# A change to a kernel

A Trainium2 kernel in raw Bass. Each change is traced through the code before it is run; then its result is given, and at the end why.

## The inputs

From the reference program:

~~~python
D_MODEL = 2048
BATCH = 1
SEQ = 256
DEPTH = 2
CHUNK = 64
N_MIXERS = 2
N_GDN_LAYERS = (DEPTH + 1) // 2
N_S5_LAYERS = DEPTH // 2
GDN_K_HEADS = 16
GDN_V_HEADS = 32
GDN_HEAD_K = 128
GDN_HEAD_V = 128
GDN_CONV = 4
GDN_KEY_DIM = GDN_K_HEADS * GDN_HEAD_K
GDN_VAL_DIM = GDN_V_HEADS * GDN_HEAD_V
GDN_CONV_DIM = 2 * GDN_KEY_DIM + GDN_VAL_DIM
GDN_PROJ_DIM = GDN_CONV_DIM + GDN_VAL_DIM + 2 * GDN_V_HEADS
S5_GROUP_CH = 16
S5_GROUPS = D_MODEL // S5_GROUP_CH
S5_STATE = 64
FF_DIM = 4 * D_MODEL
PLE_DIM = 256
NORM_EPS = 1e-6
L2_EPS = 1e-6
kernel_name = 'hybrid_gdn_s5_stream_encoder'
~~~

The reference program's inputs, by name, type and shape:

~~~text
x: float32 [1, 256, 2048]
p: float32 [2, 1, 256, 256]
norm_mix: float32 [2, 2048]
norm_mlp: float32 [2, 2048]
norm_ple: float32 [2, 2048]
norm_final: float32 [2048]
gdn_w_in: float32 [1, 2048, 12352]
gdn_conv_w: float32 [1, 4, 8192]
gdn_a_log: float32 [1, 32]
gdn_dt_bias: float32 [1, 32]
gdn_o_norm: float32 [1, 128]
gdn_w_out: float32 [1, 4096, 2048]
s5_w_in: float32 [1, 2048, 2048]
s5_lam_re: float32 [1, 128, 64]
s5_lam_im: float32 [1, 128, 64]
s5_log_step: float32 [1, 128]
s5_b_re: float32 [1, 128, 64, 16]
s5_b_im: float32 [1, 128, 64, 16]
s5_c_re: float32 [1, 128, 16, 64]
s5_c_im: float32 [1, 128, 16, 64]
s5_d: float32 [1, 2048]
s5_w_out: float32 [1, 2048, 4096]
mlp_w_up: float32 [2, 2048, 8192]
mlp_w_down: float32 [2, 8192, 2048]
ple_w_proj: float32 [2, 256, 2048]
ple_w_gate: float32 [2, 2048, 2048]
~~~

## The kernel

This version passes the check below. Parts that the changes do not touch are left out, as marked.

~~~python
import math
from contextlib import ExitStack
import concourse.bass as bass
from concourse import mybir
ALU = mybir.AluOpType
ACT = mybir.ActivationFunctionType
F32 = mybir.dt.float32
F32R = mybir.dt.float32r
def span(x, n):
    return slice(x, x + n) if isinstance(x, int) else bass.ds(x, n)
P = 128
NT = 256
D = 2048
KT = D // P
FF = 4 * D
KH = 16
QUARTERS = 4
QK = KT // QUARTERS
# ... lines 19 to 22 left out
V_MIX, V_MLP, V_PLE, V_FIN, V_D = 0, 32, 64, 96, 112
H_BETA, H_NGC, H_BHALF, H_BEXP, H_KD, H_COLS = 0, 4, 8, 12, 14, 16
GDN_CHUNKS = 6 * KH
# ... lines 26 to 39 left out
def trunk(nc, t, out):
    with ExitStack() as ctx:
        S = Sems(nc, ctx)
        def sb(name, shape, dt=F32, scope=ctx):
            return scope.enter_context(nc.sbuf_tensor(name, shape, dt))
        bank = [ctx.enter_context(nc.psum_tensor(f"bank{i}", [P, 512], F32)) for i in range(8)]
        acc = bank[0:2]
        A, B, C, Dk, E, F = bank[2:8]
# ... lines 48 to 126 left out
        pT = sb("pT", [P, 2, NT], F32, g2b)
# ... lines 128 to 165 left out
        w_in_d = t["gdn_w_in"][0].rearrange("(kt p) n -> p kt n", p=P)
        split4 = "(c kt p) n -> c p kt n"
        w_gout_d = t["gdn_w_out"][0].rearrange(split4, p=P, c=2)
        w_up_d = [t["mlp_w_up"][l].rearrange("(kt p) n -> p kt n", p=P) for l in range(2)]
        w_down_d = [t["mlp_w_down"][l].rearrange(split4, p=P, c=4) for l in range(2)]
        w_gate_d = [t["ple_w_gate"][l].rearrange("(kt p) n -> p kt n", p=P) for l in range(2)]
        w_pp_d = [t["ple_w_proj"][l].rearrange("(kt p) n -> p kt n", p=P) for l in range(2)]
        w_s5i_d = t["s5_w_in"][0].rearrange("(kt p) n -> p kt n", p=P)
        w_s5o_d = t["s5_w_out"][0].rearrange("(kt p) n -> p kt n", p=P)
        plan, n0, t0 = {}, GDN_CHUNKS, GDN_CHUNKS
        shapes = [("gout", 8, 4, 2)]
        for l in range(2):
            if l == 1:
                shapes += [("s5in", 4, 4, 4), ("s5out", 8, 4, 4)]
            for hf in range(2):
                shapes += [(f"up{l}{hf}", 8, 4, 4), (f"down{l}{hf}", 8, 4, 2)]
            shapes += [(f"ple{l}", 4, 4, 4)]
        for name, rounds, chunks, tiles in shapes:
            plan[name] = (n0, t0, rounds, chunks, tiles)
            n0 += rounds * chunks
            t0 += rounds * tiles
        N_CHUNKS = n0
# ... lines 188 to 201 left out
        def split_hi(eng, n, q, slot, landed, reused=True, par=None, later=0):
            if q == 0:
                eng.wait_ge(S(f"raw_landed{slot}"), 16 * landed)
            if reused:
                eng.wait_ge(S("weights_used"), 4 * n - 7 + q + later)
            c = slice(q * QK * P, (q + 1) * QK * P)
            eng.activation(w_hi[par][:, c], raw[slot][:, c], ACT.Copy).then_inc(S("hi_ready"), 1)
        def split_lo(eng, n, q, slot, par):
            eng.wait_ge(S("hi_ready"), 4 * n + q + 1)
            c = slice(q * QK * P, (q + 1) * QK * P)
            eng.tensor_tensor(w_lo[par][:, c], raw[slot][:, c], w_hi[par][:, c].bitcast(F32),
                              ALU.subtract).then_inc(S("lo_ready"), 1)
        def multiply(eng, n, q, par, tpar, rhs, k0=0, kend=KT, tile_free=None, last=False):
# ... lines 215 to 218 left out
            for i in range(QK):
                kt = q * QK + i
                w = slice(kt * P, (kt + 1) * P)
                eng.matmul(a[:, :], w_hi[par][:, w], rhs[:, k0 + kt, :], start=(k0 + kt == 0), stop=False)
                mm = eng.matmul(a[:, 0:NT], w_lo[par][:, w], rhs[:, k0 + kt, 0:NT], start=False,
                                stop=(k0 + kt == kend - 1))
            mm.then_inc(S("weights_used"), 1)
        def half_copy(eng, n_end, tau, par, first=False, later=0):
            eng.wait_ge(S("weights_used"), 4 * n_end + later)
# ... lines 228 to 233 left out
        def norm_feed_scalar(eng, k, tile, gain, updated):
# ... lines 235 to 238 left out
            if gain is not None:
                norm_hi(eng, tile, gain)
        def norm_hi(eng, tile, gain):
            eng.activation(act[:, span(tile, 1), 0:NT], h[:, span(tile, 1), :], ACT.Copy,
                           scale=vec[:, span(tile + gain, 1)]).then_inc(S("norm_hi"), 1)
        def norm_lo(eng, k, tile, gain):
            eng.wait_ge(S("norm_hi"), tile + (KT * k + 1))
            eng.scalar_tensor_tensor(act[:, span(tile, 1), NT:2 * NT], h[:, span(tile, 1), :], vec[:, span(tile + gain, 1)],
                                     act[:, span(tile, 1), 0:NT].bitcast(F32), ALU.mult, ALU.subtract).then_inc(S("act_ready"), 1)
# ... lines 248 to 263 left out
        def s5_rounds(eng, tile):
            for j in range(4):
                tile(0, j)
            with eng.Fori(1, 3) as i:
# ... lines 268 to 273 left out
        norm_of, h_done, upd = {}, {}, 0
        k = 0
        for name in plan:
            if name[:2] == "up" and name[3] == "0" or name[:3] == "ple" or name == "s5in":
                norm_of[name] = k
# ... lines 279 to 283 left out
        feeds = {"gout": (0, V_MLP), "down01": (1, V_PLE), "ple0": (2, None), "s5out": (3, V_MLP + 16),
                 "down11": (4, V_PLE + 16), "ple1": (5, None)}
        scaled_before, tiles_scaled = {}, 0
        for name in plan:
            scaled_before[name] = tiles_scaled
            if name[:2] == "up" or name[:3] == "ple":
                tiles_scaled += plan[name][2] * plan[name][4]
        gain_of = {"up00": V_MLP, "ple0": V_PLE, "s5in": V_MIX + 16, "up10": V_MLP + 16, "ple1": V_PLE + 16}
# ... lines 292 to 296 left out
        def s5_weights(eng, m):
            n0 = plan["s5in"][0]
# ... lines 299 to 303 left out
            load(eng, m % 4, src, 4 * (n0 + m) - 12)
        block = ctx.enter_context(nc.Block())
        @block.sync
        def _(sp):
# ... lines 308 to 317 left out
            with sp.Fori(0, KH - 1) as r:
# ... lines 319 to 365 left out
            def sub_loads(name, i, j):
                n0 = plan[name][0]
# ... lines 368 to 374 left out
                elif name[:3] == "ple":
                    l = int(name[3])
                    src = w_gate_d[l][:, :, col(512, j * P)]
                elif name == "s5in":
# ... lines 379 to 381 left out
                load(sp, j, src, i * 16 + (4 * (n0 + j) - (12 if name != "gout" else 8)))
                if name[:3] == "ple":
# ... lines 384 to 388 left out
            for name, (n0, t0, rounds, chunks, tiles) in plan.items():
                first = 0
                if name == "ple0":
# ... lines 392 to 397 left out
                if name == "s5in":
# ... lines 399 to 412 left out
                with sp.Fori(first, rounds) as i:
# ... lines 414 to 425 left out
        def _(pe):
            for name in ("sq_summed", "sq_summed"):
                pe.sem_inc(S(name), 1)
            def turn_x(src, again):
                for g in range(8):
                    bk = (C, Dk, E, F)[g % 4]
# ... lines 432 to 453 left out
            for kt in range(KT):
                mm = pe.matmul(A[:, :], ba_hl[:, kt, :, :].rearrange("p s n -> p (s n)"), act[:, kt, :], start=(kt == 0),
                               stop=(kt == KT - 1))
# ... lines 457 to 501 left out
            def core(r, s):
# ... lines 503 to 527 left out
                elif s == 4:
# ... lines 529 to 532 left out
                    for b in range(2):
                        mm = pe.transpose(E[:, b * P:(b + 1) * P], kq[:, 1, b, :], ident)
# ... lines 535 to 608 left out
                elif s == 16:
                    w("osq_ready")
                    pe.matmul(E[:, :], ones, osq[:, :, :].rearrange("p m q -> p (m q)"), start=True, stop=True).then_inc(S("osum_done"), 1)
# ... lines 612 to 622 left out
            with pe.Fori(0, KH - 1) as r:
                head(r, False)
            head(KH - 1, True)
            def turn_p(l):
                pe.wait_ge(S("p_in"), 16 * (l + 1))
                for e in range(2):
                    for b in range(2):
                        mm = pe.transpose(E[:, e * NT + b * P:e * NT + (b + 1) * P], pn[:, b, e * P:(e + 1) * P], ident)
                mm.then_inc(S("p_turned"), 1)
# ... lines 632 to 640 left out
                if not isinstance(v, int) or v:
                    pe.wait_ge(S("b_copied"), v)
                for a in range(2):
                    for ri in range(2):
                        mm = pe.transpose(C[:, (2 * a + ri) * P:(2 * a + ri + 1) * P],
                                          b_pow[:, a, ri, :, :].rearrange("p t q -> p (t q)"), ident)
                mm.then_inc(S("b_turned"), 1)
                pe.wait_ge(S("C_ready"), v + 1)
                if not isinstance(v, int) or v:
                    pe.wait_ge(S("k_copied"), v)
                for a in range(2):
                    for ri in range(2):
                        mm = pe.matmul(Dk[32 * a:32 * a + 32, 0:P], b_pow[:, a, ri, 0, :], c_pow[:, a, ri, 0:P],
                                       start=(ri == 0), stop=(ri == 1))
                mm.then_inc(S("k_done"), 1)
            def state_inputs(ct, i, j):
                pe.wait_ge(S(f"u_in{j}"), i * 64 + 64)
                pe.wait_ge(S(f"b_in{j % 2}"), i * 32 + 16 * (j // 2 + 1))
                if ahead(i, j, -2):
                    pe.wait_ge(S("rotated_in"), ct - 1)
                for a in range(4):
                    for ri in range(2):
                        mm = pe.matmul((A, B)[j % 2][:, (2 * a + ri) * 64:(2 * a + ri + 1) * 64], m_b[:, j % 2, a, ri, :],
                                       uf[:, j, a, :], start=True, stop=True)
                mm.then_inc(S("v_done"), 1)
            def outputs(ct, i, j):
                pe.wait_ge(S(f"c_in{j % 2}"), i * 160 + 80 * (j // 2 + 1))
                pe.wait_ge(S("x_ready"), ct + 1)
                if not isinstance(ct, int) or ct >= 2:
                    pe.wait_ge(S("z_ready"), ct - 1)
                for a in range(4):
                    dst = (C, Dk)[j % 2][:, a * 64:(a + 1) * 64]
                    later = (C, Dk)[j % 2][:, a * 64 + 1:(a + 1) * 64]
                    pe.matmul(dst, m_t[:, j % 2, a, :], uf[:, j, a, :], start=True, stop=False)
                    pe.matmul(later, m_c[:, j % 2, a, 0, :], x[:, j % 2, 0, a, 0:63], start=False, stop=False)
                    mm = pe.matmul(later, m_c[:, j % 2, a, 1, :], x[:, j % 2, 1, a, 0:63], start=False, stop=True)
                mm.then_inc(S("y_done"), 1)
            def by_channel(ct, j):
                pe.wait_ge(S("z_ready"), ct + 1)
                if not isinstance(ct, int) or ct >= 2:
                    pe.wait_ge(S("s5_lo"), ct)
                for t_ in range(4):
                    for a in range(4):
                        mm = pe.matmul((E, F)[j % 2][32 * a:32 * a + 32, t_ * 64:(t_ + 1) * 64], ident[:, 32 * t_:32 * t_ + 32],
                                       z5[:, j % 2, a * 64:(a + 1) * 64], start=True, stop=True)
                mm.then_inc(S("z_turned"), 1)
            def back_one(i, j):
                return (i, j - 1) if j else (i - 1, 3)
            def s5_out_early(c, q):
                n0, t0 = plan["s5out"][0:2]
                pe.wait_ge(S("s5_lo"), 1 + QK * (q + 1))
                multiply(pe, n0 + c, q, c, c, mid, tile_free=t0 + c - 1 if q == 0 else None)
            def s5_in_tile(i, j):
                n0, t0 = plan["s5in"][0:2]
                ct = i * 4 + j
                state_inputs(ct, i, j)
                for q in range(QUARTERS):
                    if ahead(i, j, 3):
                        multiply(pe, ct + (n0 + 3), q, (j + 1) % 2, (j + 1) % 2, act, tile_free=ct + (t0 + 2) if q == 0 else None)
                    elif q < 2:
                        s5_out_early(*((0, 0), (0, 1), (1, 0), (1, 1), (0, 2), (1, 2))[2 * (j - 1) + q])
                    if q == 0 and ahead(i, j, -1):
                        outputs(ct - 1, *back_one(i, j))
# ... lines 704 to 718 stand in the diff
                            multiply(pe, n0 + c, q, c % 2, c % 2, act, tile_free=t0 + c - 1 if q == 0 else None)
                    s5_rounds(pe, s5_in_tile)
                    outputs(KT - 1, 3, 3)
                    for ct in (KT - 2, KT - 1):
                        by_channel(ct, ct)
                    for c in range(2):
                        s5_out_early(c, 3)
                    continue
                def product_round(i):
                    for j in range(2 if name == "s5out" and isinstance(i, int) else 0, 4):
                        n = i * 4 + (n0 + j)
                        two = tiles == 2
                        tj = j // 2 if two else j
                        tau = i * tiles + (t0 + tj)
                        for q in range(QUARTERS):
                            if name in norm_of and j == 0 and isinstance(i, int):
                                pe.wait_ge(S("act_ready"), 1 + KT * norm_of[name] + QK * (q + 1))
                            if name == "gout" and j < 2 and isinstance(i, int):
                                pe.wait_ge(S("mid_lo"), 1 + KH // 2 * j + QK // 2 * (q + 1))
                            if name[:4] == "down" and j < 2 and isinstance(i, int):
                                pe.wait_ge(S("hidden_lo"), 1 + 32 * (2 * int(name[4]) + int(name[5])) + KT * j + QK * (q + 1))
# ... lines 740 to 746 stand in the diff
                        if name in unit_of and j == 3:
                            turn_b_and_kernel(i + unit_of[name])
                        if name == "ple0" and j == 0 and isinstance(i, int):
                            turn_p(0)
                            pe.wait_ge(S("pT_ready"), 1)
                            pe.wait_ge(S("b_copied"), UNITS)
                            pe.wait_ge(S("k_copied"), UNITS)
                        if name[:3] == "ple":
                            l = int(name[3])
                            ct = 4 * i + j
                            pe.wait_ge(S(f"wp_in{j % 2}"), 16 * (8 * l + 1 + j // 2) + 32 * i)
                            if l or j >= 2:
                                pe.wait_ge(S("proj_read"), 1 + 16 * l + 4 * i + j - 1)
                            else:
                                pe.wait_ge(S("proj_read"), 1 + 4 * i)
                            pe.matmul((C, Dk)[j % 2][:, 0:NT], wp[:, j % 2, 0, :], pT[:, 0, :], start=True, stop=False)
                            pe.matmul((C, Dk)[j % 2][:, 0:NT], wp[:, j % 2, 1, :], pT[:, 1, :], start=False,
                                      stop=True).then_inc(S("projected"), 1)
                product_round(0)
                with pe.Fori(1, rounds) as i:
                    product_round(i)
            norm_sum(pe, K_FINAL)
            for g in range(8):
                b, c4 = g % 2, g // 2
                pe.wait_ge(S("final_ready"), 4 * c4 + 4)
                if g >= 2:
                    pe.wait_ge(S("row_ready"), g - 1)
                for a in range(4):
                    mm = pe.transpose((A, B)[g % 2][:, a * P:(a + 1) * P], h[:, 4 * c4 + a, b * P:(b + 1) * P], ident)
                mm.then_inc(S("row_turned"), 1)
        @block.scalar
        def _(se):
            for name in ("o_log",):
                se.sem_inc(S(name), 1)
            link_n = [0]
            def link(ins):
                link_n[0] += 1
                ins.then_inc(S("scalar_setup"), 1)
                se.wait_ge(S("scalar_setup"), link_n[0])
                return ins
            def A_(dst, src, f=ACT.Copy, **kw):
                return se.activation(dst, src, f, **kw)
            params = [(rows[0:64, 3, :], t["s5_lam_re"][0].rearrange("(q g) p -> q (g p)", g=2), "lam_in"),
                      (rows[64:128, 3, :], t["s5_lam_im"][0].rearrange("(q g) p -> q (g p)", g=2), "lam_in"),
                      (ls2[0:64, 0:2], t["s5_log_step"][0].rearrange("(q g) -> q g", g=2), "lam_in"),
                      (eps[:, :], t["constants"][:, C_EPS:C_EPS + 1], "params_in"),
                      (rows[0:32, 0, :], t["norm_mix"].rearrange("l (k p) -> (l k) p", p=P), "params_in"),
                      (rows[32:64, 0, :], t["norm_mlp"].rearrange("l (k p) -> (l k) p", p=P), "params_in"),
                      (rows[64:96, 0, :], t["norm_ple"].rearrange("l (k p) -> (l k) p", p=P), "params_in"),
                      (rows[96:112, 0, :], t["norm_final"].rearrange("(k p) -> k p", p=P), "params_in"),
                      (rows[112:128, 0, :], t["s5_d"][0].rearrange("(k p) -> k p", p=P), "params_in")]
            for dst, src, name in params:
                se.dma_start(dst, src, allow_slow_non_contiguous=dst.shape[-1] == 1).then_inc(S(name), 16)
            se.wait_ge(S("vectors_turned"), 1)
            link(A_(cf[:, 0:2, :].rearrange("p a b -> p (a b)"), F[:, 0:P]))
            A_(cf[:, 2, :], F[:, P:P + 64], ACT.Exp).then_inc(S("vectors_ready"), 1)
            for b in range(2):
                se.wait_ge(S(("x_in", "x_in1")[b]), 16)
                mm = A_(h0[:, 8 * b:8 * b + 8, :].rearrange("p k n -> p (k n)"), xn[:, b, :], ACT.Square,
                        accum_out=stat[:, b:b + 1])
                mm.then_inc(S("x_squared"), 1)
            se.wait_ge(S("x_squared"), 2)
            se.wait_ge(S("params_in"), 16 * N_PARAMS)
# ... lines 810 to 815 left out
            for kt in range(KT):
                se.wait_ge(S("x_turned"), kt // 2 + 1)
                A_(act[:, kt, 0:NT], (C, Dk, E, F)[kt // 2 % 4][:, (kt % 2) * NT:(kt % 2 + 1) * NT],
                   scale=vec[:, V_MIX + kt:V_MIX + kt + 1]).then_inc(S("x_hi"), 1)
# ... lines 820 to 844 left out
            for g in range(8):
                se.wait_ge(S("x_turned"), 8 + g + 1)
                se.wait_ge(S("x_squared"), 2)
                A_(h0[:, 2 * g:2 * g + 2, :].rearrange("p k n -> p (k n)"), (C, Dk, E, F)[g % 4][:, :]).then_inc(S("h0_ready"), 1)
# ... lines 849 to 870 left out
            def o_lengths(r):
                se.wait_ge(S("osum_done"), r + 1)
                A_(fl(orn), E[:, :], ACT.Ln, scale=1.0 / (128 * 128), bias=eps[:, 0:1]).then_inc(S("o_log"), 1)
# ... lines 874 to 906 left out
            def core(r, s):
# ... lines 908 to 923 left out
                elif s == 4:
                    w("kv_turned", 2, 1)
                    for hd in range(2):
                        mm = A_(Kbe[:, hd, :], E[:, P:2 * P], scale=col(H_BEXP + hd))
                    mm.then_inc(S("sides_ready"), 1)
                    for hd in range(2):
                        mm = A_(kd[:, hd, :], E[:, 0:P], scale=col(H_KD + hd))
# ... lines 931 to 1023 left out
            with se.Fori(0, KH - 1) as r:
                head(r, False)
            head(KH - 1, True)
            def splits(i, name, j):
                n0, t0, rounds, chunks, tiles = plan[name]
                s = (j + 1) % 4
                n = i * 4 + (n0 + j + 1)
# ... lines 1031 to 1033 left out
                for q in range(QUARTERS):
                    split_hi(se, n, q, s, i + landed_before(n0 + j + 1), par=(j + 1) % 2,
                             later=q if first_out and j == 1 and q >= 2 else 0)
            def tile_post(name, i, j, tj):
                n0, t0, rounds, chunks, tiles = plan[name]
                tau = i * tiles + (t0 + tj)
                half_copy(se, i * 4 + (n0 + j + 1), tau, tj % 2, later=3 if name == "s5out" and isinstance(i, int) and j == 0 else 0)
# ... lines 1041 to 1044 left out
                elif name[:3] == "ple":
# ... lines 1046 to 1050 left out
                if name in feeds and (name != "s5out" or j % 2):
                    k, gain = feeds[name]
                    tile = i * 4 + j if name[:3] == "ple" else i * 2 + j // 2
# ... lines 1054 to 1066 left out
                se.dma_start(one_of(b_dram, v), b_out[:, :]).then_inc(S("b_saved"), 16)
            def kernel_out(v):
                se.wait_ge(S("K_ready"), v + 1)
                se.dma_start(k_dram[idx(v * 64, 64)], k_out[0:64, :]).then_inc(S("k_saved"), 16)
            def c_turned_out(v):
                se.wait_ge(S("c_turned"), v + 1)
                if not isinstance(v, int) or v:
                    se.wait_ge(S("c_saved"), v * 16)
                A_(c_pow[:, :, :, 0:32].rearrange("p a r q -> p r a q"),
                   A[:, 0:NT].rearrange("p (r q) -> p r q", r=2)[:, :, 0:64].rearrange("p r (a q) -> p r a q", a=2)
                   ).then_inc(S("c_copied"), 1)
            def rotations(v):
                se.wait_ge(S("turns_ready"), v + 1)
                if not isinstance(v, int) or v:
                    se.wait_ge(S("b_saved"), v * 32)
                fl2 = lambda a: a.rearrange("p a n -> p (a n)")
                A_(fl2(r_out[:, 0, :, :]), fl2(chunk_turns[:, :, :]), ACT.Abs).then_inc(S("turn_sized"), 1)
                A_(fl2(r_out[:, 1, :, :]), fl2(chunk_turns[:, :, :]), ACT.Sin, scale=TWO_PI)
                se.wait_ge(S("turn_sized"), v + 1)
                A_(fl2(r_out[:, 0, :, :]), fl2(r_out[:, 0, :, :]), ACT.Sin, scale=-TWO_PI,
                   bias=tcol[:, 5:6]).then_inc(S("rot_made"), 1)
                se.wait_ge(S("rot_made"), v + 1)
                se.dma_start(one_of(r_dram, v), r_out[:, :, :, :].rearrange("p s a n -> p s (a n)")).then_inc(S("b_saved"), 16)
            def s5_unit(i, name, j):
                v = i + unit_of[name]
                if j == 0 and (not isinstance(v, int) or v):
                    unit_out(v - 1)
                if j == 1:
                    c_turned_out(v)
                if j == 2:
                    rotations(v)
                    if not isinstance(v, int) or v:
                        kernel_out(v - 1)
            def gelu(step, ct, j):
                if step == 0:
                    se.wait_ge(S("y_done"), ct + 1)
                    if not isinstance(ct, int) or ct:
                        se.wait_ge(S("z_ready"), ct)
                    A_(gl[:, 0, :], (C, Dk)[j % 2][:, 0:NT], ACT.Square, scale=math.sqrt(0.044715)).then_inc(S("gelu_sq"), 1)
                elif step == 1:
                    se.wait_ge(S("gelu_arg"), ct + 1)
                    A_(gl[:, 0, :], gl[:, 1, :], ACT.Tanh, scale=math.sqrt(2 / math.pi)).then_inc(S("gelu_tanh"), 1)
            def s5_hi(ct, i, j):
                se.wait_ge(S("z_turned"), ct + 1)
                A_(mid[:, idx(ct), 0:NT].rearrange("p o (c t) -> p (o c) t", t=4), (E, F)[j % 2][:, 0:NT].rearrange("p (t c) -> p c t", t=4),
                   scale=0.5).then_inc(S("s5_hi"), 1)
            def back(i, j, d):
                return (i, j - d) if j >= d else (i - 1, j - d + 4)
            def s5_tile(i, j):
                n0, t0 = plan["s5in"][0:2]
                ct = i * 4 + j
                if ahead(i, j, 2):
                    half_copy(se, ct + (n0 + 3), ct + (t0 + 2), j % 2)
                if ct + 6 < KT + 4:
                    s5_weights(se, ct + 6)
                for q in range(QUARTERS):
                    if ahead(i, j, 2):
                        split_hi(se, ct + (n0 + 4), q, j, i + landed_before(n0 + j + 4), par=j % 2)
                    if q == 2 and ahead(i, j, -1):
                        gelu(0, ct - 1, (j + 3) % 4)
                if ahead(i, j, -1):
                    gelu(1, ct - 1, (j + 3) % 4)
                if ahead(i, j, -2):
# ... lines 1130 to 1144 stand in the diff
                            split_hi(se, n0 + c, q, c, landed_before(n0 + c), par=c % 2)
                        if c < 3:
                            half_copy(se, n0 + c, t0 + c - 1, c - 1)
                    for ct in range(KT):
                        s5_tile(ct // 4, ct % 4)
                    for step in range(2):
                        gelu(step, KT - 1, 3)
# ... lines 1152 to 1161 stand in the diff
                            se.wait_ge(S("p_turned"), 1)
                            A_(pT[:, :, :].rearrange("p e n -> p (e n)"), E[:, :]).then_inc(S("pT_ready"), 1)
                            unit_out(UNITS - 1)
                        if name == "ple0" and j == 2 and isinstance(i, int):
                            kernel_out(UNITS - 1)
                        if name in unit_of:
                            s5_unit(i, name, j)
                        if tiles == 4 or j % 2:
                            tile_post(name, i, j, j if tiles == 4 else j // 2)
                if name == "up00":
                    se.wait_ge(S("t_in"), 16)
# ... lines 1173 to 1178 stand in the diff
                        if j < 3:
                            splits(i, name, j)
                        if tiles == 4 or j % 2:
                            tile_post(name, i, j, j if tiles == 4 else j // 2)
            norm_root(se, K_FINAL)
            for g in range(8):
                se.wait_ge(S("row_turned"), g + 1)
                A_(row_out[g], (A, B)[g % 2][:, :]).then_inc(S("row_ready"), 1)
        @block.gpsimd
        def _(gp):
            if "s5in" not in plan:
                return
            gp.dma_start(tcol[:, :], t["constants"][:, C_PAR:C_PAR + 6]).then_inc(S("t_in"), 16)
            side = []
            for tap in range(4):
                side.append((rows[64 * (tap % 2):64 * (tap % 2) + 64, 1 + tap // 2, :],
                             t["gdn_conv_w"][0][tap].rearrange("(k p) -> k p", p=P)))
            side += [(ba_w.rearrange("p (k n) -> p k n", k=KT), w_in_d[:, :, 12288:12352]),
                     (abias[:, 0, :], t["gdn_a_log"].to_broadcast([P, 32])),
                     (abias[:, 1, :], t["gdn_dt_bias"].to_broadcast([P, 32])),
                     (masks[:, :, :], t["constants"][:, C_U:C_U + 640].rearrange("p (m q) -> p m q", m=5)),
                     (upper_half[:, :], t["constants"][:, C_HALF:C_HALF + P]),
                     (onorm[:, :], t["gdn_o_norm"].rearrange("l (p o) -> (l p) o", o=1))]
            assert len(side) == SIDE_PARAMS
            for dst, src in side:
                gp.dma_start(dst, src, allow_slow_non_contiguous=dst.shape[-1] == 1).then_inc(S("side_in"), 16)
            gp.wait_ge(S("gc_turned_out"), 1)
            gp.dma_start(gc_dram.rearrange("b i q -> (b i q)").rearrange("(k p) -> k p", p=P),
                         gcT[0:64, :]).then_inc(S("gc_saved"), 16)
            gp.wait_ge(S("gc_saved"), 16)
            gp.dma_start(gcr[:, :, :].rearrange("p (b h) q -> p b (h q)", b=2), gc_rows(0)).then_inc(S("gc_saved"), 16)
            gp.wait_ge(S("t_in"), 16)
            gp.wait_ge(S("setup_vectors"), 7)
            gp.wait_ge(S("mid_lo"), 1 + KH)
            gp.dma_start(chunk_no[:, :], t["constants"][:, C_T:C_T + 64]).then_inc(S("chunks_in"), 16)
            gp.wait_ge(S("chunks_in"), 16)
            TT = gp.tensor_tensor
            done = [0]
            def step(ins, v=0, first=0):
                ins.then_inc(S("pool_step"), 1)
                done[0] += 1
                gp.wait_ge(S("pool_step"), v * UNIT_STEPS + first + done[0])
            UNIT_STEPS = 16
            gp.memset(b_pow[:, :, :, :, :].rearrange("p a r t q -> p (a r t q)"), 0.0)
            gp.memset(k_out[:, :], 0.0)
            gp.memset(c_blk[:, :, :, :].rearrange("p e g q -> p (e g q)"), 0.0)
            TT(same_ch[0:64, 0:32], ident[0:64, 0:32], ident[0:64, 32:64], ALU.add)
            re = lambda k: powers[:, 0, k - 1, :]
            im = lambda k: powers[:, 1, k - 1, :]
            p0, p1, p2, p3 = (prod[:, k // 2, (k % 2) * 64:(k % 2) * 64 + 64] for k in range(4))
            gp.tensor_copy(re(1), s5v[:, 5, :])
            gp.tensor_copy(im(1), s5v[:, 6, :])
            TT(p3, s5v[:, 0, :], s5v[:, 0, :], ALU.mult)
            step(TT(s5v[:, 1:3, :], s5v[:, 1:3, :], s5v[:, 1:3, :], ALU.add))
            TT(s5v[:, 1:3, :], s5v[:, 1:3, :], s5v[:, 1:3, :], ALU.add)
            TT(s5v[:, 0, :], p3, p3, ALU.mult)
            TT(p0, re(1), re(1), ALU.mult)
            TT(p1, im(1), im(1), ALU.mult)
            step(TT(p2, re(1), im(1), ALU.mult))
            TT(re(2), p0, p1, ALU.subtract)
            step(TT(im(2), p2, p2, ALU.add))
            TT(p0, re(2), re(1), ALU.mult)
            step(TT(p1, im(2), im(1), ALU.mult))
# ... lines 1242 to 1328 left out
            with gp.Fori(1, UNITS) as v:
# ... lines 1330 to 1348 left out
            gp.wait_ge(S("h_updated"), 1 + h_done["ple0"])
# ... lines 1350 to 1353 left out
            gp.wait_ge(S("h_updated"), 1 + h_done["s5in"])
# ... lines 1355 to 1375 left out
        def _(ve):
# ... lines 1377 to 1415 left out
            for kt in range(KT):
                ve.wait_ge(S("x_hi"), 2 * (kt // 2) + 2)
                STT(act[:, kt, NT:2 * NT], (C, Dk, E, F)[kt // 2 % 4][:, (kt % 2) * NT:(kt % 2 + 1) * NT],
                    vec[:, V_MIX + kt:V_MIX + kt + 1], act[:, kt, 0:NT].bitcast(F32), ALU.mult,
# ... lines 1420 to 1651 left out
            with ve.Fori(0, KH - 1) as r:
# ... lines 1653 to 1658 left out
            def tile_post(name, i, j, tj):
                n0, t0, rounds, chunks, tiles = plan[name]
# ... lines 1661 to 1671 left out
                elif name[:3] == "ple":
# ... lines 1673 to 1700 left out
                if name in feeds and feeds[name][1] is not None and (name != "s5out" or j % 2):
                    norm_lo(ve, feeds[name][0], i * 2 + j // 2, feeds[name][1])
                    norm_add(ve, feeds[name][0], i * 2 + j // 2)
                if name[:3] == "ple" and not (isinstance(i, int) and i * 4 + j < 2):
# ... lines 1705 to 1712 left out
                        ve.wait_ge(S("z_turned"), ct - 1)
                    STT(z5[:, j % 2, :], gl[:, 0, :], 1.0, (C, Dk)[j % 2][:, 0:NT], ALU.add, ALU.mult).then_inc(S("z_ready"), 1)
            def s5_lo(ct, j):
                ve.wait_ge(S("s5_hi"), ct + 1)
                tok = lambda a: a.rearrange("p o (c t) -> p (o c) t", t=4)
                STT(tok(mid[:, idx(ct), NT:2 * NT]), (E, F)[j % 2][:, 0:NT].rearrange("p (t c) -> p c t", t=4), 0.5, tok(mid[:, idx(ct), 0:NT]).bitcast(F32), ALU.mult,
                    ALU.subtract).then_inc(S("s5_lo"), 1)
            def input_ready(ct, tau, par):
                sum_halves(ve, tau, par, summed[:, par, :])
                ve.wait_ge(S("acc_freed"), tau + 1)
                if not isinstance(ct, int) or ct >= 2:
                    ve.wait_ge(S("u_saved"), ct * 16 - 16)
                by_turn = lambda a: a.rearrange("p (c t) -> p t c", t=4)
                TT(u[:, par, :, :], by_turn(summed[:, par, :]), by_turn(rms[:, :]), ALU.mult).then_inc(S("u_ready"), 1)
            def s5_tile(i, j):
                n0, t0 = plan["s5in"][0:2]
                ct = i * 4 + j
                a = j % 2
                split = lambda q: split_lo(ve, ct + (n0 + 4), q, j, j % 2) if ahead(i, j, 2) else None
                cos, sin = (m_r[:, a, k, :, :].unsqueeze(2).to_broadcast([P, 4, 2, 64]) for k in range(2))
                if ahead(i, j, 2):
                    input_ready(ct + 2, ct + (t0 + 2), j % 2)
                split(0)
                ve.wait_ge(S("v_done"), ct + 1)
                ve.wait_ge(S(f"r_in{a}"), i * 64 + 32 * (j // 2 + 1))
                V = (A, B)[a][:, :].rearrange("p (a r c) -> p a r c", a=4, r=2)
                TT(in_cos[:, :, :, :], V, cos, ALU.mult)
                TT(in_sin[:, :, :, :], V, sin, ALU.mult).then_inc(S("rotated_in"), 1)
                split(1)
                ve.wait_ge(S("rotated_in"), ct + 1)
                if ahead(i, j, -1):
                    ve.wait_ge(S("st_read"), ct)
                TT(st[:, :, 0, :], in_cos[:, :, 0, :], in_sin[:, :, 1, :], ALU.add)
                TT(st[:, :, 1, :], in_cos[:, :, 1, :], in_sin[:, :, 0, :], ALU.subtract).then_inc(S("st_ready"), 1)
                split(2)
                ve.wait_ge(S("st_ready"), ct + 1)
                for pr in range(4):
                    decay = s5v[:, 0, idx(ct * 4 + pr)].to_broadcast([P, 64])
                    for e in range(2):
                        last = ve.tensor_tensor_scan(st[:, pr, e, :], decay, st[:, pr, e, :], 0.0, ALU.mult, ALU.add)
                last.then_inc(S("scanned"), 1)
                split(3)
                ve.wait_ge(S("scanned"), ct + 1)
                if ahead(i, j, -1):
                    ve.wait_ge(S("x_ready"), ct)
                TT(x_cos[:, :, :, :], st[:, :, :, :], cos, ALU.mult).then_inc(S("x_turned_by_cos"), 1)
                if ahead(i, j, -1):
                    gelu(0, ct - 1, (j + 3) % 4)
                    gelu(1, ct - 1, (j + 3) % 4)
                if ahead(i, j, -2):
                    s5_lo(ct - 2, (j + 2) % 4)
            def splits(i, name, j):
                n0 = plan[name][0]
                if name == "s5out" and isinstance(i, int) and j == 0:
                    return
                for q in range(QUARTERS):
                    split_lo(ve, i * 4 + (n0 + j + 1), q, (j + 1) % 4, (j + 1) % 2)
            for name, (n0, t0, rounds, chunks, tiles) in plan.items():
                last_phase = name == list(plan)[-1]
                if name == "gout":
                    ve.wait_ge(S("h_loaded"), 16)
                elif h_done[name]:
# ... lines 1775 to 1783 stand in the diff
                            split_lo(ve, n0 + c, q, c, c % 2)
                        if c < 3:
                            input_ready(c - 1, t0 + c - 1, c - 1)
                    s5_rounds(ve, s5_tile)
                    for step in range(2):
                        gelu(step, KT - 1, 3)
                    for j in (2, 3):
                        s5_lo(12 + j, j)
                    continue
# ... lines 1793 to 1805 stand in the diff
                            splits(rounds - 1, name, j)
                        if tiles == 4 or j % 2:
                            tile_post(name, rounds - 1, j, j if tiles == 4 else j // 2)
            norm_add(ve, K_FINAL, KT - 1)
            ve.wait_ge(S("h_updated"), 1 + H_FINAL)
            norm_scale(ve, K_FINAL)
            for kt in range(KT):
                STT(h[:, kt, :], h[:, kt, :], vec[:, V_FIN + kt:V_FIN + kt + 1], rms[:, :], ALU.mult,
                    ALU.mult).then_inc(S("final_ready"), 1)
_INS = ["x", "p", "norm_mix", "norm_mlp", "norm_ple", "norm_final", "gdn_w_in", "gdn_conv_w", "gdn_a_log",
        "gdn_dt_bias", "gdn_o_norm", "gdn_w_out", "s5_w_in", "s5_lam_re", "s5_lam_im", "s5_log_step", "s5_b_re",
        "s5_b_im", "s5_c_re", "s5_c_im", "s5_d", "s5_w_out", "mlp_w_up", "mlp_w_down", "ple_w_proj", "ple_w_gate"]
def _constants():
    import numpy as np
    i = np.arange(P)
    row, col = i[:, None], i[None, :]
    same = row // 64 == col // 64
    below = row > col
    s32, s16 = row // 32 == col // 32, row // 16 == col // 16
    parts = [row == col, np.ones((P, P)), (row <= col) & same, same, -1.0 * (below & s16), below & s32 & ~s16,
             below & same & ~s32, np.broadcast_to(row < 64, (P, P)), np.broadcast_to(row >= 64, (P, P)),
             np.broadcast_to(np.arange(NT), (P, NT))]
    odd = (row // 16) % 2
    parts += [1 - odd, odd, odd - 1, -odd, np.full((P, 1), MAGIC), np.full((P, 1), math.pi / 2), np.full((P, 1), EPS)]
    return np.ascontiguousarray(np.concatenate([np.asarray(a, np.float32) for a in parts], axis=1))
def kernel(**inputs):
    import numpy as _np
    import concourse.bacc as _bacc
    from concourse import mybir as _mybir
    from concourse.bass_utils import run_bass_kernel_spmd as _run
    nc = _bacc.Bacc("TRN2", target_bir_lowering=False, num_devices=1)
    arrays, tensors = {}, {}
    for name in _INS + ["constants"]:
        a = _constants() if name == "constants" else _np.ascontiguousarray(inputs[name])
        arrays[f"in_{name}_dram"] = a
        tensors[name] = nc.dram_tensor(f"in_{name}_dram", a.shape, _mybir.dt.from_np(a.dtype), kind="ExternalInput").ap()
    out = nc.dram_tensor("out_0_dram", (1, NT, D), _mybir.dt.float32, kind="ExternalOutput").ap()
    trunk(nc, tensors, out)
    r = _run(nc, [arrays], core_ids=[0])
    return r.results[0]["out_0_dram"]
~~~

## The check

Each version is built for the chip and then run in the instruction-level simulator with its race detector on. The run must end, and the outputs must be finite and agree with the reference within bounds. A version can fail by a data race, a semaphore race, a deadlock, NaN or inf, wrong values, a read of memory that it has not written, or a refusal by the build. The simulator fills memory that was never written with NaN and refuses most reads of bytes that still belong to an earlier tile.

## Change 1, to the kernel above

~~~diff
--- before.py
+++ after.py
@@ -704,15 +704,15 @@
                     if q == 1 and ahead(i, j, -2):
                         by_channel(ct - 2, j)
             for name, (n0, t0, rounds, chunks, tiles) in plan.items():
-                if name[:3] == "ple":
-                    if name == "ple1":
-                        turn_p(1)
-                        pe.wait_ge(S("pT_ready"), 2)
+                if name == "up10":
+                    turn_p(1)
+                if name == "ple1":
+                    pe.wait_ge(S("pT_ready"), 2)
                 if name == "s5in":
                     for q in range(QUARTERS):
                         pe.wait_ge(S("act_ready"), 1 + KT * norm_of[name] + QK * (q + 1))
                         multiply(pe, n0, q, 0, 0, act, tile_free=t0 - 1 if q == 0 else None)
-                        if q == 1:
+                        if q == 3:
                             norm_sum(pe, norm_of[name])
                     for c in (1, 2):
                         for q in range(QUARTERS):
@@ -740,7 +740,7 @@
                             multiply(pe, n, q, j % 2, tj % 2, act if tiles == 4 and name != "s5out" else mid,
                                      k0=KT * (j % 2) if two else 0, kend=2 * KT if two else KT,
                                      tile_free=tau - 1 if q == 0 and (not two or j % 2 == 0) else None)
-                            if q == 1 and name in norm_of and j == 0 and isinstance(i, int):
+                            if q == 3 and name in norm_of and j == 0 and isinstance(i, int):
                                 norm_sum(pe, norm_of[name])
                         if name in unit_of and j == 0:
                             turn_c(i + unit_of[name])
@@ -1130,15 +1130,12 @@
                     s5_hi(ct - 2, *back(i, j, 2))
             for name, (n0, t0, rounds, chunks, tiles) in plan.items():
                 last_phase = name == list(plan)[-1]
-                if name[:3] == "ple":
-                    l = int(name[3])
-                    if l:
-                        se.wait_ge(S("p_turned"), 2)
-                        A_(pT[:, :, :].rearrange("p e n -> p (e n)"), E[:, :]).then_inc(S("pT_ready"), 1)
+                if name == "up10":
+                    se.wait_ge(S("p_turned"), 2)
+                    A_(pT[:, :, :].rearrange("p e n -> p (e n)"), E[:, :]).then_inc(S("pT_ready"), 1)
                 if name == "s5in":
-                    with se.Fori(0, KT // 2) as i:
-                        for a in range(2):
-                            norm_hi(se, i * 2 + a, gain_of[name])
+                    for kt in range(12, KT):
+                        norm_hi(se, kt, gain_of[name])
                     norm_root(se, norm_of[name])
                     for c in (1, 2, 3):
                         for q in range(QUARTERS):
@@ -1152,10 +1149,15 @@
                     for j in (2, 3):
                         s5_hi(12 + j, 3, j)
                     continue
-                full = rounds - 1 if last_phase else rounds
+                full = rounds - 1 if last_phase or name == "ple0" else rounds
                 def product_round(i):
                     for j in range(4):
                         splits(i, name, j)
+                        if name == "ple0" and j == 3 and isinstance(i, int) and i:
+                            for q in range(3):
+                                se.wait_ge(S("weights_used"), 4 * (n0 + KT - 1) + q + 1)
+                                for kt in range(QK * q, QK * (q + 1)):
+                                    norm_hi(se, kt, gain_of["s5in"])
                         if name in norm_of and j == 0 and isinstance(i, int):
                             norm_root(se, norm_of[name])
                         if name == "ple0" and j == 0 and isinstance(i, int):
@@ -1173,6 +1175,8 @@
                 product_round(0)
                 with se.Fori(1, full) as i:
                     product_round(i)
+                if name == "ple0":
+                    product_round(rounds - 1)
                 if last_phase:
                     i = rounds - 1
                     for j in range(4):
@@ -1775,9 +1779,8 @@
                     ve.wait_ge(S("h_updated"), 1 + h_done[name])
                 if name == "s5in":
                     norm_add(ve, norm_of[name], KT - 1)
-                    with ve.Fori(0, KT // 2) as i:
-                        for a in range(2):
-                            norm_lo(ve, norm_of[name], i * 2 + a, gain_of[name])
+                    for kt in range(8, KT):
+                        norm_lo(ve, norm_of[name], kt, gain_of[name])
                     norm_scale(ve, norm_of[name])
                     for c in (1, 2, 3):
                         for q in range(QUARTERS):
@@ -1793,13 +1796,18 @@
                 def product_round(i):
                     for j in range(4):
                         splits(i, name, j)
+                        if name == "ple0" and j == 3 and isinstance(i, int) and i:
+                            for kt in range(8):
+                                norm_lo(ve, norm_of["s5in"], kt, gain_of["s5in"])
                         if name in norm_of and j == 0 and isinstance(i, int):
                             norm_scale(ve, norm_of[name])
                         if tiles == 4 or j % 2:
                             tile_post(name, i, j, j if tiles == 4 else j // 2)
                 product_round(0)
-                with ve.Fori(1, rounds - 1 if last_phase else rounds) as i:
+                with ve.Fori(1, rounds - 1 if last_phase or name == "ple0" else rounds) as i:
                     product_round(i)
+                if name == "ple0":
+                    product_round(rounds - 1)
                 if last_phase:
                     for j in range(4):
                         if j < 3:
~~~

### Trace

1. Hunks in the diff's order.
- PE, phase starts: `turn_p(1)` moves from `ple1` to `up10`. The `pT_ready` wait for 2 stays at `ple1`. Touches bank E, `pn`, `p_turned`.
- PE: `norm_sum` moves from `q == 1` to `q == 3`, in `s5in` and in `product_round`.
- Scalar, phase starts: the second `pT` copy moves to `up10`. The `s5in` loop over 16 `norm_hi` shrinks to tiles 12 to 15.
- Scalar: for `ple0`, `full` becomes `rounds - 1`, so the loop runs i = 1, 2. A plain `product_round(rounds - 1)` follows. At j = 3 of it, tiles 0 to 11 get `norm_hi` behind `weights_used` waits.
- Vector: `s5in` keeps `norm_lo` for tiles 8 to 15. Tiles 0 to 7 move to j = 3 of the last `ple0` round, which is likewise unrolled as `product_round(rounds - 1)`.

2. Chunk numbers. `GDN_CHUNKS` is 96. gout starts at 96, up00 at 128, down00 at 160, up01 at 192, down01 at 224, ple0 at 256, s5in at 272. The last `ple0` chunk is 271, with i = 3, j = 3.

3. Does the early `norm_hi` overwrite `act` while PE still reads it? PE increments `weights_used` once per quarter, and `half_copy` waits for `4 * n_end`, so quarter q of chunk 271 ends at 4·271 + q + 1. The new wait is `4 * (n0 + KT - 1) + q + 1`, with n0 + 15 = 271. Quarter q is the last reader of tiles 4q to 4q+3, which are exactly the tiles then written. The increment sits on the last matmul, and the Trainium skill's TensorE page states that matmuls complete in program order. This closes.

4. Are the `norm_lo` counts right? `norm_lo` for k = 2, tile 0 waits for `norm_hi` 33, after 16 each for k = 0 and 1. Tile 7 waits for 40, which the q = 0 and q = 1 groups supply. Tiles 8 to 11 are satisfied by the q = 2 group and 12 to 15 by the new short loop. The total is 48, as before, and `act_ready` also gains 16 in tile order. Closed.

5. Can the inserted waits form a cycle? Chunk 271 needs its `lo_ready`, given by the Vector `splits` at (3, 2), and `tile_free` of tau - 1, which concerns tiles two or more back, posted at (3, 1). Both precede the inserted code on Scalar and Vector. No cycle shows. Whether `h` tiles 0 to 11 are final by then rests on left-out lines of `tile_post`; the printed `i * 4 + j < 2` guard fits a lag of two tiles, which would leave tiles 0 to 12 done by (3, 2).

6. Does moving `norm_sum` to `q == 3` starve PE? Chunk n0's quarters 2 and 3 need `act_ready`, satisfied by `norm_lo` ahead of `norm_root` on the other engines. No printed wait opposes it.

7. What does `product_round(rounds - 1)` do with an integer i = 3? In the passing code the body ran with an integer only in `product_round(0)`; later rounds had a loop register. So `isinstance(i, int)` alone meant "first round". The new guard adds `and i`, but the older ones in the same body do not. On Scalar, at i = 3, j = 0, these hold again:
- `if name in norm_of and j == 0 and isinstance(i, int): norm_root(se, norm_of[name])`, since `name[:3] == "ple"` puts `ple0` in `norm_of`.
- `if name == "ple0" and j == 0 and isinstance(i, int):`, with `se.wait_ge(S("p_turned"), 1)`, the copy of E into `pT` with a `pT_ready` increment, and `unit_out(UNITS - 1)`.
- At j = 2, `kernel_out(UNITS - 1)` runs again.
On Vector, `norm_scale(ve, 1)` runs again. `last_phase` avoids this by inlining its final round without those blocks. PE keeps `pe.Fori(1, rounds)`, so it repeats no `turn_p`, `norm_sum` or wait.

8. Is the repeated `pT` write ordered with PE's reads? The writer is `A_(pT[:, :, :]..., E[:, :])` at (3, 0). Its own wait, `p_turned` 1, has been met since round 0. The readers are `pe.matmul((C, Dk)[j % 2][:, 0:NT], wp[:, j % 2, 0, :], pT[:, 0, :], ...)` and its partner on `pT[:, 1, :]`, for every ct of `ple0`. PE's only `pT_ready` wait in `ple0` is for 1, at i = 0.

9. Does a neighbouring Scalar wait order it by accident? `splits(3, 0)` handles chunk 256 + 12 + 1 = 269. Its largest wait is 4·269 - 7 + 3 = 1072 = 4·268, meaning chunk 267 (ct 11) is finished. Projections for ct 12 to 15 follow chunks 268 to 271 on PE, after that point. Projection 12 follows a `proj_read` wait `1 + 4 * i` = 13, and projection 13 follows the same count. Those concern tile reads of C and Dk, not the later Scalar copy at (3, 0).

10. A correction of scope: projections 14 and 15 may be ordered behind the copy through tile posts of later tiles. Projection 12 is not: it follows chunk 268, whose gate multiply needs `lo_ready` of 268 (split at (2, 3)) and `tile_free` for an earlier tile. None of these follows the second `pT` copy. So Scalar's write of `pT` and PE's read at ct 12 have no order in either direction. Equal bytes in E would keep the values, but the accesses are still unordered.

11. Other effects of the same repetition. `pT_ready` reaches 2 at (3, 0), so PE's wait for 2 at `ple1` can pass before the `up10` copy: a later semaphore fault and another unordered `pT` read. `unit_out` and `kernel_out` store again to `b_dram` and `k_dram` and raise `b_saved` and `k_saved` beyond the counts used. `norm_root` and `norm_scale` would touch the norm banks and `rms` again; their bodies are left out.

12. Does `turn_p(1)` at `up10` clash on E? E's last printed S5 readers are `s5_hi` and `s5_lo`, and PE's `s5_out_early` waits `s5_lo` up to 1 + 16 before finishing `s5out`. That closes on the printed lines.

13. Weighing: steps 3 to 6 and 12 close. Steps 7 to 10 give a fault present on every schedule: the integer last round replays first-round work. The earliest printed consequence is the second `pT` copy against the projection matmul at ct 12, with the norm replay beside it in the same round. The `pT_ready` miscount comes only at `ple1`. The forecast is a data race, with a semaphore race as the main alternative.

Verdict before the run: it fails with a data race (chance of passing: 4 in 100).

### Result

The version failed with a data race.

~~~text
RaceCondition: Single-core race (core 0)
WRITE(pT) without proper synchronization with prior op READ(pT) which is PE instruction #10651, but this WRITE is only synchronized with PE instructions through #10618.
Prior Instruction I-4185 :  PE Matmult wait:S[proj_read]>=R[PE_tmp_4182] out=[dt.float32@bank4_set:[[512, 128], [1, 256]]] in=[dt.float32@pT_set:[[512, 128], [1, 256]], dt.float32@wp_set:[[512, 128], [1, 128]]] start_tensor_calc=True stop_tensor_calc=False tile_size=(128, 128) tile_position=(0, 0) 
Current Instruction I-9896 : ACT Activation wait:S[p_turned]>=1 out=[dt.float32@pT_set:[[512, 128], [1, 512]]] in=[dt.float32@bank6_set:[[512, 128], [1, 512]], 0, 1, 0] func=ActivationFunctionType.Copy  update:S[pT_ready]++1
~~~

## Trying a fix

Steps 7 and 8: ACT I-9896, waiting only for `p_turned` 1, rewrites `pT` from bank6 (E), ordered through PE #10618, while PE #10651 (I-4185) reads it. The repair must limit all four first-round guards, including `kernel_out` and Vector's `norm_scale`, to integer zero.

~~~diff
--- before.py
+++ after.py
@@ -1159,11 +1159,11 @@
                                 for kt in range(QK * q, QK * (q + 1)):
                                     norm_hi(se, kt, gain_of["s5in"])
-                        if name in norm_of and j == 0 and isinstance(i, int):
+                        if name in norm_of and j == 0 and isinstance(i, int) and not i:
                             norm_root(se, norm_of[name])
-                        if name == "ple0" and j == 0 and isinstance(i, int):
+                        if name == "ple0" and j == 0 and isinstance(i, int) and not i:
                             se.wait_ge(S("p_turned"), 1)
                             A_(pT[:, :, :].rearrange("p e n -> p (e n)"), E[:, :]).then_inc(S("pT_ready"), 1)
                             unit_out(UNITS - 1)
-                        if name == "ple0" and j == 2 and isinstance(i, int):
+                        if name == "ple0" and j == 2 and isinstance(i, int) and not i:
                             kernel_out(UNITS - 1)
                         if name in unit_of:
@@ -1800,5 +1800,5 @@
                             for kt in range(8):
                                 norm_lo(ve, norm_of["s5in"], kt, gain_of["s5in"])
-                        if name in norm_of and j == 0 and isinstance(i, int):
+                        if name in norm_of and j == 0 and isinstance(i, int) and not i:
                             norm_scale(ve, norm_of[name])
                         if tiles == 4 or j % 2:
~~~

Integer round 3 keeps the early `norm_hi` and `norm_lo` but replays no setup, so `pT_ready` is 1 after `ple0` and 2 only after the `up10` copy. The `norm_hi` total stays 48. `ple1` already passes an integer last round to `splits` and `tile_post`, which supports their left-out lines. The remaining risks are whether `h` is final for the early tiles, which bank `norm_sum` uses beside the early E copy, and when the second `pn` load is issued. Chance of passing: 80 in 100.

The patched version passed the check.

The run confirms that limiting the four guards to integer zero lets the check pass; the patched version was not run on a chip. The patch cures the fault by removing the repeated `pT` write, and it adds no wait. It keeps every part of change 1 and gives up no overlap. No guard was tested alone. The forecast's doubts about `h`, the `norm_sum` bank and the second `pn` load rested on left-out lines; they did not show in the simulator.

## Why change 1 failed

The checker's own rule, shown by its message, decides: a write needs synchronization with the earlier read. Before the change, later rounds passed a loop register, so the guards kept the copy in the first round, and `last_phase` inlined its final round without these blocks. Harm on a chip is unclear: if E still holds the first transpose, equal bytes are rewritten, but the norm bodies are left out.

The trace in hindsight. The forecast was right, by the real cause. Step 7 decided it, and steps 8 to 10 named the pair, the second copy against the projection, likely ct 12: the read's output is in C, so j is even, and chunk 270 for ct 14 is split only after the copy. Recounted, 271, 33, 40, 48, 1072 and 13 hold. Step 11 is false in three points. The first is "another unordered `pT` read" at `ple1`: before the first `ple1` projection PE waits for `act_ready`, raised by a `norm_lo` with k = 4 that waits for `norm_hi` 65, and Scalar reaches that count only in `down11`, after its `up10` copy. The second is that PE's wait for 2 "can pass before the `up10` copy": PE reaches that wait only after `down11`, whose chunks Scalar splits after the copy. The third is "a later semaphore fault": the third `pT_ready` increment comes after the two that the wait counts, all of them on Scalar, so it does not race with the wait. The extra `pT_ready` count itself is real, and the patched version lacks it, as it lacks the repeated stores. Steps 5 and 11 leaned on left-out bodies. The pass settles, for the simulator, the moved norm feeds, `norm_sum` and `turn_p(1)` weighed in steps 3 to 6 and 12.

To carry over. When a loop's last trip is peeled into a plain call with an integer index, test every `isinstance(i, int)` guard in the shared body, on each engine, since a guard that meant "first trip" now fires again.
